# A change to a kernel

A Trainium2 kernel in raw Bass. Each change is traced through the code before it is run; then its result is given, and at the end why.

## The inputs

From the reference program:

~~~python
D_MODEL = 1024
BATCH = 1
SEQ = 256
DEPTH = 2
HEAD_DIM = 64
S5_WIDTH = D_MODEL // 4
S5_GROUP = 16
S5_GROUPS = S5_WIDTH // S5_GROUP
S5_STATE = 64
MOBA_WIDTH = 3 * D_MODEL // 8
MOBA_HEADS = MOBA_WIDTH // HEAD_DIM
GDN_WIDTH = 3 * D_MODEL // 8
GDN_HEADS = GDN_WIDTH // HEAD_DIM
MIX_WIDTH = S5_WIDTH + MOBA_WIDTH + GDN_WIDTH
IN_SIZES = (S5_WIDTH, MOBA_WIDTH, MOBA_WIDTH, MOBA_WIDTH,
            GDN_WIDTH, GDN_WIDTH, GDN_WIDTH, GDN_WIDTH, GDN_HEADS, GDN_HEADS)
IN_COLS = sum(IN_SIZES)
MOBA_BLOCK = 256
MOBA_TOPK = 3
MOBA_QBLOCK = 32
GDN_CHUNK = 64
CONV_WIDTH = 4
D_FF = 7 * D_MODEL // 2
N_EXPERTS = 8
TOP_K = 2
N_DENSE = (DEPTH + 1) // 2
N_MOE = DEPTH // 2
DEEPNORM_ALPHA = (2 * DEPTH) ** 0.25
DEEPNORM_BETA = (8 * DEPTH) ** -0.25
LN_EPS = 1e-5
RMS_EPS = 1e-6
kernel_name = "hymba_s5_moba_gdn_deepnorm_moe"
F32 = jnp.float32
~~~

The reference program's inputs, by name, type and shape:

~~~text
x: float32 [1, 256, 1024]
w_in: float32 [2, 1024, 2956]
w_out: float32 [2, 1024, 1024]
s5_lam_re: float32 [2, 16, 64]
s5_lam_im: float32 [2, 16, 64]
s5_log_dt: float32 [2, 16]
s5_b_re: float32 [2, 16, 64, 16]
s5_b_im: float32 [2, 16, 64, 16]
s5_c_re: float32 [2, 16, 16, 64]
s5_c_im: float32 [2, 16, 16, 64]
s5_d: float32 [2, 16, 16]
s5_glu_w: float32 [2, 256, 256]
s5_glu_b: float32 [2, 256]
gdn_conv_w: float32 [2, 4, 1152]
gdn_a_log: float32 [2, 6]
gdn_dt_bias: float32 [2, 6]
gdn_norm_w: float32 [2, 64]
ln1_g: float32 [2, 1024]
ln1_b: float32 [2, 1024]
ln2_g: float32 [2, 1024]
ln2_b: float32 [2, 1024]
ffn_w_gate: float32 [1, 1024, 3584]
ffn_w_up: float32 [1, 1024, 3584]
ffn_w_down: float32 [1, 3584, 1024]
moe_router: float32 [1, 1024, 8]
moe_w_gate: float32 [1, 8, 1024, 3584]
moe_w_up: float32 [1, 8, 1024, 3584]
moe_w_down: float32 [1, 8, 3584, 1024]
~~~

## The kernel

This version passes the check below. Parts that the changes do not touch are left out, as marked.

~~~python
from contextlib import ExitStack
import numpy as np
import concourse.bass as bass
from concourse import mybir
ALU = mybir.AluOpType
ACT = mybir.ActivationFunctionType
F32 = mybir.dt.float32
F32R = mybir.dt.float32r
I32 = mybir.dt.int32
AX_X = mybir.AxisListType.X
P = 128
D = 1024
T = 256
L = 2
NB = T // P
KT = D // P
S5W, MBW, GDW = 256, 384, 384
HD = 64
NH = 6
# ... lines 20 to 22 left out
FF = 3584
FC = FF // 512
# ... lines 25 to 32 left out
WIN = [(0, 512), (512, 512), (1024, 384), (1408, 512), (1920, 512), (2432, 524)]
SLOT = KT * 524
SLOTS = 4
PIECE = 2048
RAWS, PARTS = 7, 3
SEQ = [(w, 0, p) for w in "GU" for p in range(2)]
# ... lines 39 to 41 left out
AT = {key: r for r, key in enumerate(SEQ)}
NP = len(SEQ)
# ... lines 44 to 47 left out
C_REV = 128 * len(_names)
C_EPS6, C_EPS5, C_HPI, C_ONE = C_REV + 8, C_REV + 9, C_REV + 10, C_REV + 11
CW = C_REV + 12
# ... lines 51 to 78 left out
A_XT, A_SLOTS = 0, KT * T
# ... lines 80 to 83 left out
A_RAW = A_SLOTS
A_XS = A_RAW + RAWS * PIECE
A_HI = A_XS + 2 * D * NB
A_LO = A_HI + PARTS * PIECE
# ... lines 88 to 94 left out
O_DT, O_U, O_T, O_A, O_MM, O_LA = 0, 1536, 3072, 4608, 6144, 9216
O_SQ, O_RN, O_TG = 4608, 6144, 7680
O_SIG = 12032
O_QKV, O_Z = 0, 2304
O_UT, O_QKM, O_MV, O_CIN, O_Y, O_GW = 3072, 3584, 5120, 5888, 8224, 8736
O_KV, O_KG, O_KD, O_UP, O_WT, O_VP, O_O, O_ST = 3072, 4608, 5376, 6144, 6912, 7680, 8448, 3072
def build(nc, x_in, w_in, w_out, consts, params, s5_b, glu_w, ln, wg, wu, wd, mg, mu, md, out):
    ctx = ExitStack()
    with ctx:
# ... lines 104 to 106 left out
        def sem(name):
            sems[name] = ctx.enter_context(nc.semaphore(name))
            return sems[name]
# ... lines 110 to 114 left out
        xT = arena[:, A_XT:A_XT + KT * T].rearrange("p (k t) -> p k t", k=KT)
        cst = sb("cst", CW)
# ... lines 117 to 126 left out
        ps = ctx.enter_context(nc.psum_tensor("ps", [P, 8, 512], F32))
        def C(name, rows=slice(0, P)):
            return cst[rows, CO[name]:CO[name] + P]
        ident = C("ident")
# ... lines 131 to 144 left out
        ys = zf(O_Y, 512).rearrange("p (f t) -> p f t", f=2)
# ... lines 146 to 157 left out
        tg, dt_, U, Tm, A = by_pair(O_TG), by_pair(O_DT), by_pair(O_U), by_pair(O_T), by_pair(O_A)
# ... lines 159 to 167 left out
        S = zf(O_ST, 384).rearrange("p (j e) -> p j e", j=3)
        osq = up
        raw = [arena[:, A_RAW + PIECE * i:A_RAW + PIECE * (i + 1)] for i in range(RAWS)]
        hi = [parts(f"hi{i}", A_HI + PIECE * i, PIECE) for i in range(PARTS)]
        lo = [parts(f"lo{i}", A_LO + PIECE * i, PIECE) for i in range(PARTS)]
# ... lines 173 to 177 left out
        xg = [parts(f"xg{q}", A_XT + D * q, D) for q in range(2)]
# ... lines 179 to 185 left out
        xx, l1, beta, g_i, gsum = sm(24, 12), sm(36, 12), sm(48, 12), sm(60, 12), sm(72, 48)
# ... lines 187 to 189 left out
        nA = sm(244, 12)
# ... lines 191 to 193 left out
        def by_bh(t):
            return t.rearrange("p (r j b) -> p b j r", r=2, j=3)
        slot_loaded = [sem(f"slot_loaded_{s}") for s in range(SLOTS)]
        raw_loaded = [sem(f"raw_loaded_{s}") for s in range(RAWS)]
        hi_ready, lo_ready, piece_used = sem("hi_ready"), sem("lo_ready"), sem("piece_used")
# ... lines 199 to 204 stand in the diff
        phase_ready, c_ready = sem("phase_ready"), sem("c_ready")
        s5_params = sem("s5_params")
        bu_psum, bu_used, states_ready = sem("bu_psum"), sem("bu_used"), sem("states_ready")
        y_psum, y_sum, y_gelu, glu_psum, glu_sig = (sem(n) for n in ("y_psum", "y_sum", "y_gelu", "glu_psum",
                                                                      "glu_sig"))
        glu_bias = sem("glu_bias")
        sc_psum, sc_evac, sc_max, sc_exp, sc_norm = (sem(n) for n in ("sc_psum", "sc_evac", "sc_max", "sc_exp",
                                                                       "sc_norm"))
        pt_psum, pt_evac, pv_psum, pv_evac = (sem(n) for n in ("pt_psum", "pt_evac", "pv_psum", "pv_evac"))
        conv_done, silu_done, sq_done = sem("conv_done"), sem("silu_done"), sem("sq_done")
        nrm_psum, nrm_ln, nrm_ready, qk_ready = (sem(n) for n in ("nrm_psum", "nrm_ln", "nrm_ready", "qk_ready"))
        turned_back, turned, conv_v = sem("turned_back"), sem("turned"), sem("conv_v")
        m0_ready = sem("m0_ready")
        gate_in, gate_ln, gate_tanh, g_ready, tg_ready = (sem(n) for n in ("gate_in", "gate_ln", "gate_tanh",
                                                                            "g_ready", "tg_ready"))
        nA_exp = sem("nA_exp")
        gs_psum, gs_evac, gs_dve, gs_exp, kd_ready = (sem(n) for n in ("gs_psum", "gs_evac", "gs_dve", "gs_exp",
                                                                        "kd_ready"))
        gb_psum, gb_evac, dt_exp = sem("gb_psum"), sem("gb_evac"), sem("dt_exp")
        kv_psum, kv_evac = sem("kv_psum"), sem("kv_evac")
        kk_psum, la_ready, m_ready = sem("kk_psum"), sem("la_ready"), sem("m_ready")
        u_ready, t_psum, t_ready = sem("u_ready"), sem("t_psum"), sem("t_ready")
        a_psum, a_evac, xy_psum, xy_used = (sem(n) for n in ("a_psum", "a_evac", "xy_psum", "xy_used"))
        up_psum_, up_evac, w_psum, w_evac = (sem(n) for n in ("up_psum", "up_evac", "w_psum", "w_evac"))
        s_zero, ws_psum, qs_psum, vp_ready, su_psum, s_ready, qs_used = (
            sem(n) for n in ("s_zero", "ws_psum", "qs_psum", "vp_ready", "su_psum", "s_ready", "qs_used"))
        av_psum, o_ready, o_sq, o_ss, o_std, og_ready, zw_ready = (
            sem(n) for n in ("av_psum", "o_ready", "o_sq", "o_ss", "o_std", "og_ready", "zw_ready"))
        ot_psum, mix_ready = sem("ot_psum"), sem("mix_ready")
        res_psum, ln_var, ln_std = sem("res_psum"), sem("ln_var"), sem("ln_std")
        xs_hi, xs_lo = sem("xs_hi"), sem("xs_lo")
        gate_silu, h_ready, ht_psum, ht_hi, ht_lo, down_part = (
            sem(n) for n in ("gate_silu", "h_ready", "ht_psum", "ht_hi", "ht_lo", "down_part"))
        lg_psum, gate_exp_in, gate_exp, sel_ready, pos_psum, route_ready = (
            sem(n) for n in ("lg_psum", "gate_exp_in", "gate_exp", "sel_ready", "pos_psum", "route_ready"))
        pick_ready, pickt_psum, pickt_evac = (sem(n) for n in ("pick_ready", "pickt_psum", "pickt_evac"))
        xg_psum, xg_hi, xg_lo, ye_hi, ye_lo, sc_out, sc_added = (
            sem(n) for n in ("xg_psum", "xg_hi", "xg_lo", "ye_hi", "ye_lo", "scatter_psum", "scatter_added"))
        out_ready, out_stored = sem("out_ready"), sem("out_stored")
        dve_step, act_step, pool_step = sem("dve_step"), sem("act_step"), sem("pool_step")
        def at(i, each, n):
# ... lines 246 to 253 stand in the diff
            def __call__(self, ins):
                ins.then_inc(self.s, 1)
                self.n += 1
# ... lines 257 to 259 left out
            def then(self, ins):
                self(ins)
                self.wait()
# ... lines 263 to 281 left out
        def _(sp):
            def load_mixer(l):
                for c in range(8):
                    if c >= SLOTS:
                        sp.wait_ge(proj_psum, 13 * l + (2, 4, 6, 8)[c - SLOTS])
                    elif l and c < 3:
                        sp.wait_ge(lo_ready, (NP - 4, NP - 2, NP)[c])
                    elif l:
                        sp.wait_ge(piece_used, AT["U", FC - 1, 1] + 1)
                    dst, src = (slot_wide(c % SLOTS, WIN[c][1]), in_chunk(l, c)[0]) if c < 6 else \
                        (slot_tall(c % SLOTS), tall(w_out[l], c - 6))
                    sp.dma_start(dst, src).then_inc(slot_loaded[c % SLOTS], 16)
            def first_pieces(l, *w):
                for r in range(RAWS):
                    if r < 4:
                        sp.wait_ge(proj_psum, 13 * l + (10, 10, 13, 13)[r])
                    elif r < 6:
                        sp.wait_ge(wo_used, l + 1)
                    else:
                        sp.wait_ge(res_psum, 4 * (l + 1))
                    sp.dma_start(tiles_of(raw[r], r), piece(*w, r)).then_inc(raw_loaded[r], 16)
            def expert_weights(e):
                return [w[0, bass.ds(e, 1)].rearrange("one a b -> (one a) b") for w in (mg, mu, md)]
            def next_piece(i, r, *w):
                if r != RAWS + 1:
                    sp.wait_ge(lo_ready, at(i, NP, r - RAWS + 1 + (r == RAWS)))
                sp.dma_start(tiles_of(raw[r % RAWS], r % NP), piece(*w, r % NP)).then_inc(raw_loaded[r % RAWS], 16)
            def stream(first):
                with sp.Fori(first, first + NE - 1) as i:
                    own, following = expert_weights(i - first), expert_weights(i - (first - 1))
                    for r in range(RAWS, NP + RAWS):
# ... lines 313 to 318 stand in the diff
            dense = (wg[0], wu[0], wd[0])
            first_pieces(0, *dense)
            for r in range(RAWS, NP):
# ... lines 322 to 325 left out
            sp.wait_ge(route_ready, 1)
            most = sp.value_load(count_i[0:1, 0:1], min_val=0, max_val=T)
            with sp.If(most > P):
# ... lines 329 to 331 left out
            for b in range(NB):
                sp.wait_ge(out_ready, b + 1)
                sp.dma_start(out[0, b * P:(b + 1) * P, :], x[:, b, :]).then_inc(out_stored, 16)
            sp.wait_ge(out_stored, 16 * NB)
# ... lines 336 to 371 left out
        def turn_forward(eng, step, t):
# ... lines 373 to 378 left out
            step.then(tt(out_s[0], mt[0], mt[2], ALU.subtract))
            step(tt(mt[0], mt[3], cs, ALU.mult))
            step.then(tt(mt[2], mt[1], sn, ALU.mult))
            return tt(out_s[1], mt[0], mt[2], ALU.add)
# ... lines 383 to 390 stand in the diff
                if l:
                    pool.wait_ge(piece_used, NP)
# ... lines 393 to 411 left out
                pool.wait_ge(pt_psum, NH * (l + 1))
                pool.dma_start(lnrow, ln[2 * l].partition_broadcast(P)).then_inc(ln_loaded, 16)
                pool.wait_ge(la_ready, 6 * (l + 1))
                for v in range(1, 6):
# ... lines 416 to 418 left out
                    if v > 2:
                        pool.wait_ge(a_psum, 15 * l + 3 * (v - 2))
# ... lines 421 to 433 stand in the diff
        def _(act):
            af = nc.scalar.activation
            step = Order(act, act_step)
            def high_part(i, r):
                act.wait_ge(raw_loaded[r % RAWS], at(i, 16 * NP // RAWS, 16 * (r // RAWS + 1)))
                if i is not None or r >= PARTS:
                    act.wait_ge(piece_used, at(i, NP, r - PARTS + 1))
                af(hi[r % PARTS][:, :], raw[r % RAWS], ACT.Copy).then_inc(hi_ready, 1)
            def gathered(i):
                act.wait_ge(xg_psum, at(i, 2, 1))
                if i is None:
                    act.wait_ge(lg_psum, 1)
                else:
                    act.wait_ge(piece_used, at(i, NP, AT["U", FC - 1, 1] + 1))
                af(xg[0][:, :], ps[:, 2:4, :].rearrange("p a n -> p (a n)"), ACT.Copy).then_inc(xg_hi, 1)
# ... lines 449 to 455 stand in the diff
                        for c in range(2):
                            if c == 0:
                                act.wait_ge(down_part, i + 4)
                            else:
                                act.wait_ge(piece_used, at(i, NP, NP))
                            af(ye[0][:, 512 * c:512 * (c + 1)], ps[:, c, :], ACT.Copy).then_inc(ye_hi, 1)
                    if r + PARTS < NP:
                        high_part(i, r + PARTS)
                    elif more:
                        high_part(i + 1, r + PARTS - NP)
                    if (w, p) == ("G", 1):
                        act.wait_ge(piece_used, at(i, NP, r + 1))
                        if j:
# ... lines 469 to 478 stand in the diff
                        af(pickT[:, :], ps[:, 7, 0:T], ACT.Copy).then_inc(pickt_evac, 1)
                    if i is not None and r == AT["U", FC - 1, 1]:
                        gathered(i)
            for l in range(L):
                n_x = 2 * l
                for q in range(2):
                    act.wait_ge(xt_psum, 4 * n_x + q + 1)
                    af(xT[:, 2 * q:2 * q + 2, :], ps[:, q, :], ACT.Copy).then_inc(xt_act, 1)
                if l == 0:
# ... lines 488 to 494 stand in the diff
                        .then_inc(s5_sines, 1)
                def evac(n, *pairs):
                    act.wait_ge(proj_psum, 13 * l + n + 1)
                    for k, (dst, src) in enumerate(pairs):
                        ins = af(dst, src, ACT.Copy)
# ... lines 500 to 521 left out
                for b, bank in ((0, 5), (1, 2)):
                    act.wait_ge(proj_psum, 13 * l + 12 + b)
                    step(af(ab[:, b, :], ps[:, bank, 384:396], ACT.Copy))
                    af(zt[:, b, :], ps[:, bank, 0:384], ACT.Silu).then_inc(proj_evac, 1)
# ... lines 526 to 530 left out
                    act.wait_ge(conv_done, 2 * l + c + 1) if c < 2 else act.wait_ge(conv_v, l + 1)
                    af(qkv[:, 3 * c:3 * c + 3, :], qkv[:, 3 * c:3 * c + 3, :], ACT.Silu).then_inc(silu_done, 1)
                act.wait_ge(gate_in, l + 1)
# ... lines 534 to 544 stand in the diff
                    af(sig[:, f, :], ps[:, 6, f * T:(f + 1) * T], ACT.Tanh, bias=gbh[:, 2 * l + f:2 * l + f + 1],
                       scale=0.5).then_inc(glu_sig, 1)
                for h in range(NH):
                    act.wait_ge(pt_psum, NH * l + h + 1)
                    af(pT[:, h, :], ps[:, (7, 0)[h % 2], 0:384], ACT.Copy).then_inc(pt_evac, 1)
                act.wait_ge(gs_psum, l + 1)
                af(gsum, ps[:, 5, 0:48], ACT.Copy).then_inc(gs_evac, 1)
# ... lines 552 to 565 left out
                for q, bank in enumerate((4, 5, 2)):
                    act.wait_ge(kv_psum, 3 * l + q + 1)
                    dst = zf(O_KV + 512 * q, 512)
                    af(dst, ps[:, bank, :], ACT.Copy).then_inc(kv_evac, 1)
                for n in range(15):
# ... lines 571 to 574 left out
                    af(A[:, 4 * g:4 * g + 4, :], ps[:, (2, 5)[n % 2], :], ACT.Copy).then_inc(a_evac, 1)
                for q in range(2):
                    act.wait_ge(w_psum, 2 * l + q + 1)
                    af(wT[:, 2 * q:2 * q + 2 - q, :], ps[:, q, 0:512 - 256 * q], ACT.Copy).then_inc(w_evac, 1)
# ... lines 579 to 590 left out
                for r in range(PARTS):
                    high_part(None if l == 0 else 0, r)
                norm(2 * l)
                if l == 0:
                    for q in range(4):
                        act.wait_ge(xt_psum, 4 * (n_x + 1) + q + 1)
                        af(xs_x[0][:, 2 * q:2 * q + 2, :], ps[:, (4, 3, 6, 7)[q], :], ACT.Copy).then_inc(xs_hi, 1)
                    channel_mixer(None, False)
                    norm(1)
# ... lines 600 to 608 stand in the diff
            with act.Fori(0, NE - 1) as i:
                channel_mixer(i, True)
            channel_mixer(NE - 1, False)
            act.wait_ge(route_ready, 1)
            most = act.value_load(count_i[0:1, 0:1], min_val=0, max_val=T)
            with act.If(most > P):
                for r in range(PARTS):
# ... lines 616 to 619 left out
            for b in range(NB):
                act.wait_ge(ln_var, NB * 3 + b + 1)
                af(std[:, b:b + 1], mvar[:, 1:2], ACT.Sqrt, bias=cst[:, C_EPS5:C_EPS5 + 1]).then_inc(ln_std, 1)
        @block.vector
        def _(dve):
            v_ = nc.vector
            tt, ts, stt = v_.tensor_tensor, v_.tensor_scalar, v_.scalar_tensor_tensor
# ... lines 627 to 629 left out
            def s5_parameters():
                N = L * ST
# ... lines 632 to 648 left out
                stt(ahalf, half, -1.0, half, ALU.mult, ALU.max).then_inc(s5_reduced, 1)
# ... lines 650 to 680 left out
                ts(gbh[:, :], par[:, PO["gb"]:PO["gb"] + 4], 0.5, None, ALU.mult).then_inc(glu_bias, 1)
# ... lines 682 to 705 left out
            def s5_scan(l, t):
# ... lines 707 to 731 left out
                if t:
                    step.wait()
                    turn_forward(v_, step, 1).then_inc(states_ready, 1)
                    dve.wait_ge(states_ready, l + 1)
            def norm(n, banks, sum_of):
                for b in range(NB):
# ... lines 738 to 747 left out
                    v_.bn_aggr(mvar, stats).then_inc(ln_var, 1)
                    dve.wait_ge(ln_var, NB * n + b + 1)
                    step.then(stt(x[:, b, :], x[:, b, :], mvar[:, 0:1], lnrow[:, 0, :], ALU.subtract, ALU.mult))
                    dve.wait_ge(ln_std, NB * n + b + 1)
                    step.then(v_.reciprocal(rstd, std[:, b:b + 1]))
                    s_done = out_ready if n == 3 else x_ready
                    stt(x[:, b, :], x[:, b, :], rstd, lnrow[:, 1, :], ALU.mult, ALU.add).then_inc(s_done, 1)
                    dve.wait_ge(s_done, (0 if n == 3 else NB * n) + b + 1)
            def x_transposed(n, banks):
                for q in range(2, 4):
# ... lines 758 to 763 stand in the diff
            def pick_tokens(i):
                for b in range(NB):
                    where = pos[:, b, i:i + 1] if isinstance(i, int) else pos[:, b, bass.ds(i, 1)]
# ... lines 767 to 777 stand in the diff
                    elif more:
                        low_part(i + 1, r + PARTS - NP)
                for r in range(NP):
                    w, j, p = SEQ[r]
                    if (w, p) == ("U", 1):
                        dve.wait_ge(piece_used, at(i, NP, r + 1))
                        dve.wait_ge(gate_silu, at(i, FC, j + 1))
                        if j:
                            dve.wait_ge(ht_psum, at(i, FC, j))
                        tt(hh[:, 0:512 * nb], ps[:, 4 + nb:4 + 2 * nb, :].rearrange("p a n -> p (a n)"),
                           sg[:, 0:512 * nb], ALU.mult).then_inc(h_ready, 1)
                    if r == NP - 1 and i is not None:
                        for c in range(2):
                            dve.wait_ge(ye_hi, i * 2 + (c + 1))
                            half = slice(512 * c, 512 * (c + 1))
                            tt(ye[1][:, half], ps[:, c, :], ye[0][:, half].bitcast(F32), ALU.subtract)\
                                .then_inc(ye_lo, 1)
                        for k, bank in enumerate((2, 3, 7, 6)):
# ... lines 796 to 799 left out
                            xc = x[:, b, 512 * c:512 * (c + 1)]
                            stt(xc, ps[:, bank, :], comb[:, b, i:i + 1] if isinstance(i, int) else
                                comb[:, b, bass.ds(i, 1)], xc, ALU.mult, ALU.add).then_inc(sc_added, 1)
# ... lines 803 to 812 stand in the diff
                        dve.wait_ge(pickt_psum, i + 1)
                        pick_tokens(i + 1)
                    if i is not None and r == AT["D", FC - 2, 1]:
                        gathered(i)
# ... lines 817 to 829 stand in the diff
                for h in range(NH):
                    bank = (2, 3, 0, 1, 4, 5)[h]
                    dve.wait_ge(sc_psum, NH * l + h + 1)
                    step(stt(sc[:, h, 0:P], ps[:, bank, 0:P], SCALE, C("causal"), ALU.mult, ALU.add))
                    step(ts(sc[:, h, P:2 * P], ps[:, bank, P:2 * P], SCALE, None, ALU.mult))
                    stt(sc[:, h, 2 * P:3 * P], ps[:, bank, 2 * P:3 * P], SCALE, C("causal"), ALU.mult, ALU.add)\
                        .then_inc(sc_evac, 1)
                dve.wait_ge(sc_evac, NH * (l + 1))
                step.wait()
                step(v_.tensor_reduce(nmax[:, 0:6], sc[:, :, 0:P], AX_X, ALU.max))
                step.then(v_.tensor_reduce(nmax[:, 6:12], sc[:, :, P:3 * P], AX_X, ALU.max))
                ts(nmax, nmax, -1.0, None, ALU.mult).then_inc(sc_max, 1)
                s5_scan(l, 1)
                dve.wait_ge(sc_exp, 2 * NH * (l + 1))
# ... lines 844 to 849 left out
                for c in range(6):
                    if c % 2 == 0:
                        dve.wait_ge(proj_evac, 13 * l + 7 + c // 2)
                    step.then(ts(qkv[:, c, :], cin[:, c, 0:T], cw[:, c, 0:1], None, ALU.mult))
                    for w in range(1, 4):
                        ins = stt(qkv[:, c, :], cin[:, c, w:w + T], cw[:, c, w:w + 1], qkv[:, c, :],
                                  ALU.mult, ALU.add)
# ... lines 857 to 859 left out
                            step.then(ins)
                dve.wait_ge(proj_evac, 13 * (l + 1))
# ... lines 862 to 874 stand in the diff
                                  ps[:, 3, f * T:(f + 1) * T], ALU.mult, ALU.add)
                    if f:
# ... lines 877 to 882 stand in the diff
                dve.wait_ge(glu_sig, 2 * (l + 1))
                step.then(stt(sig, sig, 1.0, ys, ALU.add, ALU.mult))
                ts(xT[:, 0:2, :], sig, 0.5, None, ALU.mult).then_inc(mix_ready, 1)
                dve.wait_ge(pv_psum, l + 1)
                step(v_.tensor_copy(xT[:, 2:4, :], ps[:, 1, :]))
                v_.tensor_copy(xT[:, 4, :], ps[:, 4, 0:T]).then_inc(pv_evac, 1)
                dve.wait_ge(gs_evac, l + 1)
                step(ts(ngc, gsum[:, 0:12], -1.0, None, ALU.mult))
                tt(ekl, gsum[:, 12:24], gsum[:, 0:12], ALU.subtract).then_inc(gs_dve, 1)
                dve.wait_ge(nrm_ready, l + 1)
                step(stt(qkv[:, 0:3, :], qkv[:, 0:3, :], SCALE, rn[:, 0:3, :], ALU.mult, ALU.mult))
                tt(qkv[:, 3:6, :], qkv[:, 3:6, :], rn[:, 3:6, :], ALU.mult).then_inc(qk_ready, 1)
                for q, bank in enumerate((7, 0, 1)):
                    dve.wait_ge(gb_psum, 3 * l + q + 1)
                    tt(dt_[:, 4 * q:4 * q + 4, :], ps[:, bank, :].rearrange("p (i c) -> p i c", i=4),
                       C("negu").unsqueeze(1).to_broadcast([P, 4, P]), ALU.add).then_inc(gb_evac, 1)
# ... lines 899 to 901 left out
                for q, bank in enumerate((3, 6, 7, 0, 1, 4)):
# ... lines 903 to 911 left out
                    tt(U[:, ij, :], idb.to_broadcast([P, 2, P]), M[0][:, ij, :], ALU.subtract).then_inc(u_ready, 1)
                for g in range(3):
                    dve.wait_ge(t_psum, 3 * l + g + 1)
                    tt(Tm[:, 4 * g:4 * g + 4, :], idb.to_broadcast([P, 4, P]),
                       ps[:, (0, 1, 3)[g], :].rearrange("p (i c) -> p i c", i=4), ALU.subtract).then_inc(t_ready, 1)
# ... lines 917 to 928 left out
                v_.memset(S, 0.0).then_inc(s_zero, 1)
                for v in range(5):
                    for g in range(3):
# ... lines 932 to 938 left out
                        tt(U[:, i4, :], U[:, i4, :], ps[:, (4, 6, 7)[g], :].rearrange("p (i c) -> p i c", i=4),
                           ALU.subtract).then_inc(xy_used, 1)
                for b in range(NB):
                    dve.wait_ge(up_psum_, NB * l + b + 1)
                    v_.tensor_copy(up[:, b, :], ps[:, (2, 5)[b], 0:384]).then_inc(up_evac, 1)
# ... lines 944 to 947 left out
                for n in range(NC):
# ... lines 949 to 952 left out
                    tt(vp[rows, b, :], up[rows, b, :], ps[rows, 3, 0:384], ALU.subtract).then_inc(vp_ready, 1)
# ... lines 954 to 958 left out
                    tt(o[rows, b, :].rearrange("p (j r d) -> p j r d", j=3, r=2),
                       ps[rows, 4, 0:384].rearrange("p (j r d) -> p j r d", j=3, r=2),
                       by_bh(eg)[rows, b].unsqueeze(3).to_broadcast([64, 3, 2, HD]), ALU.mult).then_inc(qs_used, 1)
# ... lines 962 to 969 left out
                    if c:
                        dve.wait_ge(qs_used, NC * l + n + 1)
                        dve.wait_ge(av_psum, NB * l + b + 1)
                        tt(o[:, b, :], o[:, b, :], ps[:, 7, 0:384], ALU.add).then_inc(o_ready, 1)
# ... lines 974 to 980 left out
                    o3 = o[:, b, :].rearrange("p (h d) -> p h d", h=NH)
                    dve.wait_ge(o_sq, NB * l + b + 1)
                    v_.tensor_reduce(ss[:, 6 * b:6 * b + 6], osq[:, b, :].rearrange("p (h d) -> p h d", h=NH),
                                     AX_X, ALU.add).then_inc(o_ss, 1)
                    dve.wait_ge(o_std, NB * l + b + 1)
                    step.then(v_.reciprocal(rsum[:, 6 * b:6 * b + 6], ss[:, 6 * b:6 * b + 6]))
# ... lines 987 to 1011 stand in the diff
            m1, m2, ex, g1, g2 = (rt[:, 96 + 2 * k:98 + 2 * k] for k in (3, 4, 2, 5, 6))
            dif = rt[:, 98:100]
            rev = cst[:, C_REV:C_REV + NE].unsqueeze(1).to_broadcast([P, 2, NE])
            def b8(a):
                return a.unsqueeze(2).to_broadcast([P, 2, NE])
            dve.wait_ge(lg_psum, 1)
            step.then(v_.tensor_copy(lg, ps[:, 0, 0:16].rearrange("p (b e) -> p b e", b=2)))
            def first_max(src, m, one_hot):
                step.then(v_.tensor_reduce(m, src, AX_X, ALU.max))
                step.then(tt(t8, src, b8(m), ALU.is_equal))
# ... lines 1022 to 1027 left out
            tt(dif, m2, m1, ALU.subtract).then_inc(gate_exp_in, 1)
            tt(sel_, oh1, oh2, ALU.add).then_inc(sel_ready, 1)
# ... lines 1030 to 1035 left out
            for e0 in (0, NE):
                step(tt(comb[:, :, e0:e0 + NE], oh1, oh2, ALU.add))
            step(v_.memset(comb[:, :, 16:17], 0.0))
            step(v_.memset(pos[:, :, 16:17], -1.0))
            dve.wait_ge(sel_ready, 1)
            dve.wait_ge(pos_psum, 1)
            step.then(stt(t8, ps[:, 1, 0:16].rearrange("p (b e) -> p b e", b=2), 1000.0, sel_, ALU.add, ALU.mult))
            step(ts(pos[:, :, 0:NE], t8, -1000.0, None, ALU.add))
            step(ts(pos[:, :, NE:2 * NE], t8, -1000.0 - P, None, ALU.add))
            step.then(v_.tensor_reduce(m1[:, 0:1], ps[:, 1, 16:24], AX_X, ALU.max))
            v_.tensor_copy(count_i[:, 0:1], m1[:, 0:1]).then_inc(route_ready, 1)
            dve.wait_ge(route_ready, 1)
# ... lines 1048 to 1053 stand in the diff
            most = dve.value_load(count_i[0:1, 0:1], min_val=0, max_val=T)
            with dve.If(most > P):
                for r in range(PARTS):
                    low_part(NE, r)
# ... lines 1058 to 1060 left out
            norm(3, None, None)
        @block.tensor
        def _(pe):
# ... lines 1064 to 1081 stand in the diff
                             stop=(k == KT - 1))
                return ins
            def tokens(bank, n, w, c0, b):
                for k in range(KT):
                    ins = mm(ps[:, bank, 0:n], xT[:, k, b * P:(b + 1) * P], w[:, k, c0:c0 + n], start=(k == 0),
                             stop=(k == KT - 1))
                return ins
            PRODUCTS = ((0, hi), (1, hi), (0, lo))
            def gather(i, part):
                if part == 0:
# ... lines 1092 to 1109 stand in the diff
                    w, j, p = SEQ[r]
                    pe.wait_ge(lo_ready, at(i, NP, r + 1))
                    if (w, p) == ("G", 0):
                        if j == 0:
# ... lines 1114 to 1121 stand in the diff
                    if (w, p) == ("U", 0) and (j or i is not None):
                        pe.wait_ge(h_ready, at(i, FC, j))
                    if (w, p) == ("D", 0):
                        pe.wait_ge(ht_lo, at(i, FC, j + 1))
                    if w != "D":
                        bank = 4 if w == "G" else 4 + nb
                        for b in range(nb):
                            for k in range(4):
                                kk = 4 * p + k
                                for n, (a, part) in enumerate(PRODUCTS):
                                    ins = mm(ps[:, bank + b, :], tok[a][:, kk * nt + b * P:kk * nt + (b + 1) * P],
                                             tiles_of(part[r % PARTS], r)[:, k, :], start=(kk == 0 and n == 0),
                                             stop=(kk == KT - 1 and n == 2))
                    else:
                        for b in range(nb):
                            for c in range(2):
                                for q in range(2):
                                    h0 = 512 * b + P * (2 * p + q)
                                    for n, (a, part) in enumerate(PRODUCTS):
                                        ins = mm(ps[:, 2 * b + c, :], hT[j % 2][a][:, h0:h0 + P],
                                                 tiles_of(part[r % PARTS], r)[:, q, 512 * c:512 * (c + 1)],
                                                 start=(j == 0 and p == 0 and q == 0 and n == 0),
                                                 stop=(j == FC - 1 and p == 1 and q == 1 and n == 2))
# ... lines 1145 to 1152 stand in the diff
                                pe.wait_ge(sc_added, i * 4 + 1)
# ... lines 1154 to 1160 stand in the diff
                        continue
                    if r == AT["G", 1, 1]:
                        pe.wait_ge(sc_added, i * 4 + 1)
                        for b in range(NB):
                            ins = tr(ps[:, 7, b * P:(b + 1) * P], pick[:, b, :].bitcast(F32), ident)
                        ins.then_inc(pickt_psum, 1)
                    if r == AT["G", FC - 1, 1]:
                        gather(i, 0)
                    if r == AT["D", FC - 2, 1]:
                        gather(i, 1)
                if i is None:
                    return
                pe.wait_ge(pickt_evac, i + 1)
                pe.wait_ge(xg_lo, i + 2)
                pe.wait_ge(ht_lo, at(i, FC, FC))
                for k, bank in enumerate((2, 3, 7, 6)):
                    c, b = divmod(k, 2)
                    pe.wait_ge(ye_lo, i * 2 + (c + 1))
                    for part in range(2):
# ... lines 1180 to 1186 stand in the diff
                w = [slot_wide(c % SLOTS, WIN[c][1]) for c in range(len(WIN))]
                chunk(l, 0)
                features(4, 0, w[0], 0)
# ... lines 1190 to 1218 left out
                for h in range(NH):
                    bank = (2, 3, 0, 1, 4, 5)[h]
# ... lines 1221 to 1225 left out
                pe.wait_ge(sc_evac, NH * l + 2)
                s5_in(1)
                chunk(l, 4)
                pe.wait_ge(sc_evac, NH * l + 4)
# ... lines 1230 to 1234 left out
                pe.wait_ge(sc_evac, NH * (l + 1))
# ... lines 1236 to 1249 left out
                pe.wait_ge(y_gelu, l + 1)
# ... lines 1251 to 1257 left out
                for h in range(NH):
                    if h >= 2:
                        pe.wait_ge(pt_evac, NH * l + h - 1)
# ... lines 1261 to 1263 left out
                pe.wait_ge(pt_evac, NH * (l + 1))
                pe.wait_ge(proj_evac, 13 * l + 11)
                for h in range(NH):
                    j, rows = h // 2, slice(64 * (h % 2), 64 * (h % 2) + 64)
                    bank, c0 = ((1, 0), (1, T), (4, 0))[j]
# ... lines 1269 to 1274 left out
                pe.wait_ge(g_ready, l + 1)
# ... lines 1276 to 1363 left out
                for n in range(NC):
# ... lines 1365 to 1383 left out
                    if c:
# ... lines 1385 to 1390 left out
                        ins.then_inc(av_psum, 1)
# ... lines 1392 to 1401 left out
                for b in range(NB):
                    pe.wait_ge(og_ready, NB * l + b + 1)
                    for j in range(3):
                        ins = tr(ps[:, 3 + b, j * P:(j + 1) * P], o[:, b, j * P:(j + 1) * P], ident)
                    ins.then_inc(ot_psum, 1)
                    pe.wait_ge(mix_ready, 3 * l + 2 + b)
                    for c in range(2):
# ... lines 1409 to 1419 stand in the diff
            ins.then_inc(lg_psum, 1)
            pe.wait_ge(sel_ready, 1)
            sel_ = rt[:, 64:80]
            mm(ps[:, 1, 0:8], C("before"), sel_[:, 0:8], start=True, stop=True)
            mm(ps[:, 1, 8:16], C("ones"), sel_[:, 0:8], start=True, stop=False)
            mm(ps[:, 1, 8:16], C("before"), sel_[:, 8:16], start=False, stop=True)
            mm(ps[:, 1, 16:24], C("ones"), sel_[:, 0:8], start=True, stop=False)
            mm(ps[:, 1, 16:24], C("ones"), sel_[:, 8:16], start=False, stop=True).then_inc(pos_psum, 1)
# ... lines 1428 to 1439 left out
def kernel(x, w_in, w_out, s5_lam_re, s5_lam_im, s5_log_dt, s5_b_re, s5_b_im, s5_c_re, s5_c_im, s5_d, s5_glu_w,
# ... lines 1441 to 1448 left out
    G, N, Q = 16, 64, 16
# ... lines 1450 to 1486 left out
~~~

## The check

Each version is built for the chip and then run in the instruction-level simulator with its race detector on. The run must end, and the outputs must be finite and agree with the reference within bounds. A version can fail by a data race, a semaphore race, a deadlock, NaN or inf, wrong values, a read of memory that it has not written, or a refusal by the build. The simulator fills memory that was never written with NaN and refuses most reads of bytes that still belong to an earlier tile. The race detector takes semaphore waits and drains, with what follows from them, as order. Queue order serves between TensorE's matmuls and transposes, except in the row-tile case below; on another engine it does not order a compute instruction's write after an earlier compute instruction's read, whatever the distance. It also counts as data races, when nothing orders them, two engines on one PSUM bank and 32-partition quadrant, reads included; two matmuls from different row tiles of one tiling mode into one bank and quadrant; and two Pool instructions in which different Q7 cores both read or both write the same 16 partitions, the cores being counted from each operand's start partition. A wait on an engine's compute instruction covers its earlier compute instructions. Most reads of SBUF or PSUM bytes last written under another tensor's name are refused, padding included.

## Change 1, to the kernel above

~~~diff
--- before.py
+++ after.py
@@ -199,6 +199,7 @@
         wo_used = sem("wo_used")
         x_loaded, cst_loaded, par_loaded, b_loaded, glu_loaded, ln_loaded = (
             sem(n) for n in ("x_loaded", "cst_loaded", "par_loaded", "b_loaded", "glu_loaded", "ln_loaded"))
+        ident_loaded, tail_loaded = sem("ident_loaded"), sem("tail_loaded")
         x_ready, xt_psum, xt_act, xt_dve = (sem(n) for n in ("x_ready", "xt_psum", "xt_act", "xt_dve"))
         proj_psum, proj_evac = sem("proj_psum"), sem("proj_evac")
         s5_step, s5_reduced, s5_sines = sem("s5_step"), sem("s5_reduced"), sem("s5_sines")
@@ -246,8 +247,9 @@
             return n if i is None else i * each + (each + n)
         def blocks_of(i):
             return NB if i is None else 1
-        def after_transposes(i):
-            return [AT["U", 0, 1] if i is None else AT["G", 1, 0]] + [AT["D", j - 1, 0] for j in range(1, FC)]
+        AFTER_H = [AT["G", 1, 0]] + [AT["D", j - 1, 0] for j in range(1, FC)]
+        def h_bank(i, j):
+            return 6 if i is not None else 4 if j else 0
         class Order:
             def __init__(self, eng, s):
                 self.eng, self.s, self.n = eng, s, 0
@@ -313,6 +315,7 @@
                         next_piece(i, r, *(own if r < NP else following))
                 for r in range(RAWS, NP):
                     next_piece(first + NE - 1, r, *expert_weights(NE - 1))
+            sp.dma_start(ident, consts[:, 0:P]).then_inc(ident_loaded, 16)
             sp.dma_start(x[:, 0, :], x_in[0, 0:P, :]).then_inc(x_loaded, 16)
             sp.dma_start(x[:, 1, :], x_in[0, P:T, :]).then_inc(x_loaded, 16)
             load_mixer(0)
@@ -383,8 +386,10 @@
         @block.gpsimd
         def _(pool):
             step = Order(pool, pool_step)
-            pool.dma_start(cst[:, :], consts).then_inc(cst_loaded, 16)
+            pool.dma_start(cst[:, C_REV:CW], consts[:, C_REV:CW]).then_inc(tail_loaded, 16)
             pool.dma_start(par[:, :], params).then_inc(par_loaded, 16)
+            pool.wait_ge(slot_loaded[0], 16)
+            pool.dma_start(cst[:, P:C_REV], consts[:, P:C_REV]).then_inc(cst_loaded, 16)
             pool.dma_start(b_pad, s5_b[0]).then_inc(b_loaded, 16)
             pool.dma_start(gw, glu_w[0]).then_inc(glu_loaded, 16)
             for l in range(L):
@@ -421,13 +426,17 @@
                     pool.tensor_tensor(M[v % 2], LA[:, :, 1, :],
                                        C(f"lv{v}").unsqueeze(1).to_broadcast([P, 12, P]), ALU.mult)\
                         .then_inc(m_ready, 1)
+                pool.wait_ge(av_psum, NB * (l + 1))
+                for r in range(PARTS):
+                    pool.wait_ge(hi_ready, (0, NP)[l] + r + 1)
+                    pool.tensor_tensor(lo[r][:, :], raw[r], hi[r][:, :].bitcast(F32), ALU.subtract).then_inc(lo_ready, 1)
                 pool.wait_ge(x_ready, 2 * NB * l + NB)
                 if l == 0:
                     pool.wait_ge(s5_params, 1)
                     phase_table(pool, step, 1)
                     pool.wait_ge(phase_ready, 2)
                 pool.dma_start(lnrow, ln[2 * l + 1].partition_broadcast(P)).then_inc(ln_loaded, 16)
-            pool.wait_ge(xt_psum, 16)
+            pool.wait_ge(xt_psum, 20)
             pool.wait_ge(xs_lo, 4 + NB)
             pool.tensor_scalar(x, x, ALPHA, None, ALU.mult).then_inc(sc_added, 1)
         @block.scalar
@@ -449,7 +458,6 @@
             def channel_mixer(i, more):
                 nb = blocks_of(i)
                 hT = hT_d if i is None else hT_e
-                after_tr = after_transposes(i)
                 for r in range(NP):
                     w, j, p = SEQ[r]
                     if r == NP - 1 and i is not None:
@@ -469,10 +477,10 @@
                             act.wait_ge(h_ready, at(i, FC, j))
                         af(sg[:, 0:512 * nb], ps[:, 4:4 + nb, :].rearrange("p a n -> p (a n)"),
                            ACT.Silu).then_inc(gate_silu, 1)
-                    if r in after_tr:
-                        j = after_tr.index(r)
+                    if r in AFTER_H:
+                        j = AFTER_H.index(r)
                         act.wait_ge(ht_psum, at(i, FC, j + 1))
-                        src = ps[:, 4:6, :].rearrange("p a n -> p (a n)") if i is None else ps[:, 6, :]
+                        src = ps[:, h_bank(i, j):h_bank(i, j) + nb, :].rearrange("p a n -> p (a n)")
                         af(hT[j % 2][0][:, :], src, ACT.Copy).then_inc(ht_hi, 1)
                     if i is not None and r == AT["G", 1, 1]:
                         act.wait_ge(pickt_psum, i + 1)
@@ -488,7 +496,7 @@
                     act.wait_ge(par_loaded, 16)
                     af(s5s[:, 0:16], par[:, PO["ldt"]:PO["ldt"] + 16], ACT.Exp).then_inc(s5_step, 1)
                     af(nA, par[:, PO["alog"]:PO["alog"] + 12], ACT.Exp).then_inc(nA_exp, 1)
-                    act.wait_ge(cst_loaded, 16)
+                    act.wait_ge(tail_loaded, 16)
                     act.wait_ge(s5_reduced, 1)
                     af(s5s[:, 32:48], s5s[:, 64:80], ACT.Sin).then_inc(s5_sines, 1)
                     af(s5s[:, 48:64], s5s[:, 80:96], ACT.Sin, bias=cst[:, C_HPI:C_HPI + 1], scale=-1.0)\
@@ -534,11 +542,11 @@
                 af(l1, l1, ACT.Exp, scale=-1.0).then_inc(gate_ln, 1)
                 act.wait_ge(gate_ln, 2 * l + 1)
                 af(l1, l1, ACT.Ln, bias=cst[:, C_ONE:C_ONE + 1]).then_inc(gate_ln, 1)
+                act.wait_ge(y_sum, l + 1)
+                af(ys, ys, ACT.Gelu_apprx_tanh).then_inc(y_gelu, 1)
                 act.wait_ge(proj_evac, 13 * (l + 1))
                 af(by_bh(beta), ab[:, :, 6:12].rearrange("p b (j r) -> p b j r", j=3), ACT.Tanh, scale=0.5)\
                     .then_inc(gate_tanh, 1)
-                act.wait_ge(y_sum, l + 1)
-                af(ys, ys, ACT.Gelu_apprx_tanh).then_inc(y_gelu, 1)
                 act.wait_ge(glu_psum, l + 1)
                 act.wait_ge(glu_bias, 1)
                 for f in range(2):
@@ -600,9 +608,11 @@
             for b in range(NB):
                 act.wait_ge(x_ready, 2 * NB + b + 1)
                 af(xs[0][:, b * D:(b + 1) * D], x[:, b, :], ACT.Copy).then_inc(xs_hi, 1)
-            for q in range(2):
-                act.wait_ge(xt_psum, 12 + q + 1)
-                af(xT[:, 2 * q:2 * q + 2, :], ps[:, (4, 3)[q], :], ACT.Copy).then_inc(xt_act, 1)
+                for q in range(4 - 2 * b):
+                    act.wait_ge(xt_psum, 12 + 4 * b + q + 1)
+                    af(xT[:, 2 * q:2 * q + 2, b * P:(b + 1) * P],
+                       ps[:, (4, 3, 6, 7)[q], :].rearrange("p (k t) -> p k t", k=2)[:, :, b * P:(b + 1) * P],
+                       ACT.Copy).then_inc(xt_act, 1)
             act.wait_ge(gate_exp_in, 1)
             af(rt[:, 100:102], rt[:, 98:100], ACT.Exp).then_inc(gate_exp, 1)
             gathered(None)
@@ -758,6 +768,8 @@
                     dve.wait_ge(xt_psum, 4 * n + q + 1)
                     v_.tensor_copy(xT[:, 2 * q:2 * q + 2, :], ps[:, banks[q], :]).then_inc(xt_dve, 1)
             def low_part(i, r):
+                if i is None and r == PARTS:
+                    dve.wait_ge(lo_ready, PARTS)
                 dve.wait_ge(hi_ready, at(i, NP, r + 1))
                 tt(lo[r % PARTS][:, :], raw[r % RAWS], hi[r % PARTS][:, :].bitcast(F32), ALU.subtract)\
                     .then_inc(lo_ready, 1)
@@ -767,11 +779,11 @@
                     ts(pick[:, b, :], C("iota"), where, None, ALU.is_equal).then_inc(pick_ready, 1)
             def gathered(i):
                 dve.wait_ge(xg_psum, at(i, 2, 2))
-                v_.tensor_copy(xg[1][:, :], ps[:, 2:4, :].rearrange("p a n -> p (a n)")).then_inc(xg_lo, 1)
+                bank = 6 if i is None else 2
+                v_.tensor_copy(xg[1][:, :], ps[:, bank:bank + 2, :].rearrange("p a n -> p (a n)")).then_inc(xg_lo, 1)
             def channel_mixer(i, more):
                 nb = blocks_of(i)
                 hT = hT_d if i is None else hT_e
-                after_tr = after_transposes(i)
                 def low_ahead(r):
                     if r + PARTS < NP:
                         low_part(i, r + PARTS)
@@ -803,10 +815,10 @@
                         dve.wait_ge(sc_added, i * 4 + 5)
                     else:
                         low_ahead(r)
-                    if r in after_tr:
-                        j = after_tr.index(r)
+                    if r in AFTER_H:
+                        j = AFTER_H.index(r)
                         dve.wait_ge(ht_hi, at(i, FC, j + 1))
-                        src = ps[:, 4:6, :].rearrange("p a n -> p (a n)") if i is None else ps[:, 6, :]
+                        src = ps[:, h_bank(i, j):h_bank(i, j) + nb, :].rearrange("p a n -> p (a n)")
                         tt(hT[j % 2][1][:, :], src, hT[j % 2][0][:, :].bitcast(F32), ALU.subtract)\
                             .then_inc(ht_lo, 1)
                     if i is not None and r == AT["G", 1, 1]:
@@ -817,13 +829,13 @@
             for l in range(L):
                 x_transposed(2 * l, (0, 1, 6, 7))
                 if l == 0:
-                    dve.wait_ge(cst_loaded, 16)
                     dve.wait_ge(par_loaded, 16)
                     s5_parameters()
                     phase_table(v_, step, 0)
                     dve.wait_ge(phase_ready, 1)
                 else:
                     dve.wait_ge(phase_ready, 2)
+                dve.wait_ge(cst_loaded, 16)
                 c_padded(l)
                 step(v_.memset(cin[:, :, 0:3], 0.0))
                 s5_scan(l, 0)
@@ -862,13 +874,6 @@
                 x3 = xx.rearrange("p (b h) -> p b h", b=2)
                 step.then(tt(x3, ab[:, :, 0:6], pc("dtb", l, NH).unsqueeze(1).to_broadcast([P, 2, NH]), ALU.add))
                 stt(l1, xx, -1.0, xx, ALU.mult, ALU.max).then_inc(gate_in, 1)
-                dve.wait_ge(gate_ln, 2 * (l + 1))
-                step.then(stt(xx, xx, 0.0, l1, ALU.max, ALU.add))
-                na = nA[:, NH * l:NH * (l + 1)].unsqueeze(1).to_broadcast([P, 2, NH])
-                step.then(tt(x3, x3, na, ALU.mult))
-                v_.tensor_copy(by_bh(g_i), xx.rearrange("p (b j r) -> p b j r", b=2, j=3)).then_inc(g_ready, 1)
-                dve.wait_ge(gate_tanh, l + 1)
-                step(ts(beta, beta, 0.5, 0.5, ALU.mult, ALU.add))
                 dve.wait_ge(y_psum, l + 1)
                 for f in range(2):
                     stt_out = stt(ys[:, f, :], uT[:, f, :], par[:, PO["d"] + 2 * l + f:PO["d"] + 2 * l + f + 1],
@@ -877,6 +882,13 @@
                         stt_out.then_inc(y_sum, 1)
                     else:
                         step.then(stt_out)
+                dve.wait_ge(gate_ln, 2 * (l + 1))
+                step.then(stt(xx, xx, 0.0, l1, ALU.max, ALU.add))
+                na = nA[:, NH * l:NH * (l + 1)].unsqueeze(1).to_broadcast([P, 2, NH])
+                step.then(tt(x3, x3, na, ALU.mult))
+                v_.tensor_copy(by_bh(g_i), xx.rearrange("p (b j r) -> p b j r", b=2, j=3)).then_inc(g_ready, 1)
+                dve.wait_ge(gate_tanh, l + 1)
+                step(ts(beta, beta, 0.5, 0.5, ALU.mult, ALU.add))
                 dve.wait_ge(g_ready, l + 1)
                 tt(tg, C("cum").unsqueeze(1).to_broadcast([P, 12, P]), g_i.unsqueeze(2).to_broadcast([P, 12, P]),
                    ALU.mult).then_inc(tg_ready, 1)
@@ -987,25 +999,24 @@
                     step.then(tt(o3, o3, rsum[:, 6 * b:6 * b + 6].unsqueeze(2).to_broadcast([P, NH, HD]), ALU.mult))
                     tt(o[:, b, :], o[:, b, :], zt[:, b, :], ALU.mult).then_inc(og_ready, 1)
                 mixed(1)
-                low_part(None if l == 0 else 0, 0)
                 norm(2 * l, (0, 1, 2, 5), lambda q: dve.wait_ge(res_psum, 4 * l + q + 1))
                 if l == 0:
                     for q in range(4):
                         dve.wait_ge(xs_hi, q + 1)
                         tt(xs_x[1][:, 2 * q:2 * q + 2, :], ps[:, (4, 3, 6, 7)[q], :].rearrange("p (k t) -> p k t", k=2),
                            xs_x[0][:, 2 * q:2 * q + 2, :].bitcast(F32), ALU.subtract).then_inc(xs_lo, 1)
-                    low_part(None, 1)
-                    low_part(None, 2)
                     channel_mixer(None, False)
                     norm(1, (0, 1, 2, 3), lambda q: dve.wait_ge(down_part, q + 1) if q < 3 else
                          dve.wait_ge(piece_used, NP))
-            x_transposed(3, (4, 3, 6, 7))
+            for q in range(2, 4):
+                dve.wait_ge(xt_psum, 16 + q + 1)
+                v_.tensor_copy(xT[:, 2 * q:2 * q + 2, P:T],
+                               ps[:, (4, 3, 6, 7)[q], :].rearrange("p (k t) -> p k t", k=2)[:, :, P:T])\
+                    .then_inc(xt_dve, 1)
             for b in range(NB):
                 dve.wait_ge(xs_hi, 4 + b + 1)
                 tt(xs[1][:, b * D:(b + 1) * D], x[:, b, :], xs[0][:, b * D:(b + 1) * D].bitcast(F32),
                    ALU.subtract).then_inc(xs_lo, 1)
-            low_part(0, 1)
-            low_part(0, 2)
             def r8(a, n=16):
                 return rt[:, a:a + n].rearrange("p (b e) -> p b e", b=2)
             lg, t8, oh1, oh2, sel_, l2 = (r8(16 * k) for k in range(6))
@@ -1048,6 +1059,7 @@
             pick_tokens(0)
             gathered(None)
             dve.wait_ge(sc_added, 1)
+            dve.wait_ge(lo_ready, NP + PARTS)
             with dve.Fori(0, NE - 1) as i:
                 channel_mixer(i, True)
             channel_mixer(NE - 1, False)
@@ -1064,18 +1076,18 @@
             mm, tr = nc.tensor.matmul, nc.tensor.transpose
             def chunk(l, c):
                 pe.wait_ge(slot_loaded[c % SLOTS], 16 * (2 * l + c // SLOTS + 1))
-            def transpose_x(n, banks):
-                for b in range(NB):
+            def transpose_x(n, banks, blocks=range(NB)):
+                for b in blocks:
                     if n:
                         pe.wait_ge(x_ready, NB * (n - 1) + b + 1)
                     for k in range(KT):
                         c0 = (k % 2) * T + b * P
                         ins = tr(ps[:, banks[k // 2], c0:c0 + P], x[:, b, k * P:(k + 1) * P], ident)
-                        if b and k % 2:
+                        if (b or n == 3) and k % 2:
                             ins.then_inc(xt_psum, 1)
-                if n != 1:
-                    pe.wait_ge(xt_act, 2 * (n + 1 - (n > 1)))
-                    pe.wait_ge(xt_dve, 2 * (n + 1 - (n > 1)))
+                if n in (0, 2):
+                    pe.wait_ge(xt_act, n + 2)
+                    pe.wait_ge(xt_dve, n + 2)
             def features(bank, col, w, c0, last=None):
                 for k in range(KT):
                     ins = mm(ps[:, bank, col:col + T], w[:, k, c0:c0 + P], xT[:, k, :], start=(k == 0),
@@ -1092,18 +1104,18 @@
                     pe.wait_ge(pick_ready, at(i, 2, 2))
                     if i is not None:
                         pe.wait_ge(sc_added, i * 4 + 1)
-                else:
+                elif i is not None:
                     pe.wait_ge(xg_hi, at(i, 1, 1))
+                bank = 6 if i is None and part else 2
                 for k in range(KT):
                     for b in range(NB):
-                        ins = mm(ps[:, 2 + k // 4, (k % 4) * P:(k % 4 + 1) * P],
+                        ins = mm(ps[:, bank + k // 4, (k % 4) * P:(k % 4 + 1) * P],
                                  xs[part][:, b * D + k * P:b * D + (k + 1) * P], pick[:, b, :],
                                  start=(b == 0), stop=(b == NB - 1))
                 ins.then_inc(xg_psum, 1)
             def channel_mixer(i):
                 nb = blocks_of(i)
                 hT = hT_d if i is None else hT_e
-                after_tr = after_transposes(i)
                 tok = xs if i is None else xg
                 nt = T if i is None else P
                 for r in range(NP):
@@ -1114,8 +1126,9 @@
                             if i is None:
                                 pe.wait_ge(xs_lo, 4)
                             else:
+                                pe.wait_ge(xg_hi, i + 1)
                                 pe.wait_ge(xg_lo, i + 1)
-                        elif i is None:
+                        elif i is None and j > 1:
                             pe.wait_ge(ht_lo, j)
                         if j or i is not None:
                             pe.wait_ge(gate_silu, at(i, FC, j))
@@ -1145,8 +1158,8 @@
                                 if j == FC - 1 and p == 1 and (b, c) != (nb - 1, 1):
                                     ins.then_inc(down_part, 1)
                     ins.then_inc(piece_used, 1)
-                    if r in after_tr:
-                        j = after_tr.index(r)
+                    if r in AFTER_H:
+                        j = AFTER_H.index(r)
                         pe.wait_ge(h_ready, at(i, FC, j + 1))
                         if i is not None:
                             if j == 0:
@@ -1154,7 +1167,7 @@
                             pe.wait_ge(ht_lo, at(i, FC, j))
                         for b in range(nb):
                             for q in range(4):
-                                ins = tr(ps[:, (4 if i is None else 6) + b, q * P:(q + 1) * P],
+                                ins = tr(ps[:, h_bank(i, j) + b, q * P:(q + 1) * P],
                                          hh[:, 512 * b + q * P:512 * b + (q + 1) * P], ident)
                         ins.then_inc(ht_psum, 1)
                     if i is None:
@@ -1180,7 +1193,7 @@
                         ins = mm(ps[:, bank, :], pickT[:, b * P:(b + 1) * P], ye[part][:, 512 * c:512 * (c + 1)],
                                  start=(part == 0), stop=(part == 1))
                     ins.then_inc(sc_out, 1)
-            pe.wait_ge(cst_loaded, 16)
+            pe.wait_ge(ident_loaded, 16)
             pe.wait_ge(x_loaded, 32)
             for l in range(L):
                 transpose_x(2 * l, (0, 1, 6, 7))
@@ -1409,11 +1422,15 @@
                         for k in range(5, 8):
                             ins = project(k, 2 * b + c, False, k == 7)
                         ins.then_inc(res_psum, 1)
-                transpose_x(2 * l + 1, (4, 3, 6, 7))
                 if l == 0:
+                    transpose_x(1, (4, 3, 6, 7))
                     channel_mixer(None)
             rw = par[:, PO["router"]:PO["router"] + KT * NE].rearrange("p (k e) -> p k e", k=KT)
             for b in range(NB):
+                transpose_x(3, (4, 3, 6, 7), (b,))
+                pe.wait_ge(xt_act, (8, 10)[b])
+                if b:
+                    pe.wait_ge(xt_dve, 6)
                 for k in range(KT):
                     ins = mm(ps[:, 0, NE * b:NE * (b + 1)], xT[:, k, b * P:(b + 1) * P], rw[:, k, :],
                              start=(k == 0), stop=(k == KT - 1))
~~~

### Trace

1. Hunks in order.
- Two semaphores, `ident_loaded` and `tail_loaded`.
- `AFTER_H` and `h_bank`: the dense hidden transposes for j=0 move to banks 0 and 1, after piece G,1,0.
- SP loads `ident`; Pool loads the tail, then columns P to C_REV after `slot_loaded[0]`.
- Pool computes the first three `lo` pieces of each mixer and increments `lo_ready`; the x scaling waits `xt_psum` 20.
- ACT: new `src` banks, `tail_loaded`, Gelu ahead of the beta Tanh, block-wise xT copies.
- DVE: `low_part` waits for Pool, `gathered(None)` reads banks 6 and 7, `cst_loaded` wait moved, gate work after `ys`, four `low_part` calls removed, `xT` copy of block 1 only, a `lo_ready` wait before the loop.
- PE: per-block `transpose_x(3)`, `gather` banks, moved `xg_hi` wait, `j > 1`, `ident_loaded`, router waits.

2. Constants: can a reader get ahead of the pieces? The three ranges 0:P, P:C_REV, C_REV:CW cover cst without overlap. PE's first reader is the x transpose, which needs only `ident` and waits `ident_loaded` 16. ACT reads C_HPI after `tail_loaded` 16. DVE waits `cst_loaded` before `c_padded`, scan, attention masks and the rest. PE's later constants follow DVE results, such as `tg_ready`; Pool's `lv` reads follow `la_ready`. That `ident` is the first of the names, and that the bodies of `s5_parameters` and `phase_table` read nothing in the middle range, rests on lines left out; nothing printed contradicts it. Pool's wait for slot 0 cannot confuse two loads: the second load of slot 0 (c=4) waits `proj_psum` 2, after PE has waited for the first.

3. Pool's `lo` pieces: operands are SBUF, legal for Pool. For l=0 Pool waits `hi_ready` 1, 2, 3, for l=1 NP+1 to NP+3. ACT's `high_part` waited `raw_loaded`, so raw and hi are both written. Do mixed increments spoil `lo_ready`? Dense: Pool makes 1 to 3, DVE waits 3 before its r=3, so 4 is DVE's. At l=1, Pool waits `av_psum` 4, made by PE after its dense mixer waited `lo_ready` NP; so DVE's NP precede Pool's NP+1. DVE then waits NP+3 before `channel_mixer(0)`. Each value has one maker. SP's reload of raw[0] (r=7) waits `lo_ready` 2, so Pool has read it.

4. Does Pool overwrite live mixer bytes? A_XT..A_SLOTS is 2048 floats, A_XS 16384, A_HI 20480, A_LO 26624 to 32768. The slots end at 2048 + 4*4192 = 18816. The base lines 80 to 83 are left out. `O_U` spans 1536 to 3072 while `O_Z` spans 2304 to 3072, and zt lives from its Silu to the last gate while U is rewritten between them; so the pair arrays and the zf arrays need separate bases. Suppose the pair zone starts at 18816: hi covers its 1664 to 7808 (U, Tm, A, part of M), lo covers 7808 upward (M, LA, sig, which ends at 12544), then the start of qkv if the zf zone follows. PE is the last reader of these but sig, up to the A product that raises `av_psum`; DVE's M and sig reads precede `vp_ready`, which precedes it too. zt, o and osq would lie beyond lo. The reverse order would put o (8448 to 9216) under lo[0], where the last og work follows `av_psum`; but it would also put zt under ACT's hi[0], written right after ACT's o work in the passing kernel. The printed lines therefore favour the harmless layout, without proving it. This stays the largest uncertainty.

5. Pool progress: `av_psum` 2 depends on none of Pool's later work, and `hi_ready` 3 needs only raw loads and ACT. Pool's following `x_ready` wait and second lnrow load only start later. DVE needs the first lnrow, issued before. The second phase table, needed in layer 1, still comes. No cycle.

6. Dense transposes: at r=4 PE does G,1,0 in banks 4 and 5 after `gate_silu` 1, then waits `h_ready` 1 and writes banks 0 and 1. Their former readers, norm 0 on DVE, precede the x transposes. ACT waits `ht_psum` 1, DVE waits `ht_hi` 1, so their reads do not meet. D,0,0 overwrites bank 0 only after `ht_lo` 1. For h1, `h_ready` 2 implies the Silu of G1 has read banks 4 and 5; G,2,0 waits `ht_lo` 2 because `j > 1`. The last j=6 follows the same pattern. At r=4 ACT's `high_part(7)` needs `piece_used` 5, available before the transposes. hT's other half was last read by D,j-2, ahead of the transposes in PE order. Closed.

7. Block transposes: `xt_psum` totals 4+4+4+8 = 20, matching Pool. ACT waits 13 to 16 for block 0 and 17, 18 for block 1; DVE waits 19, 20. `xt_act` reaches 4 after n=2, then 8 and 10; `xt_dve` 4, then 6. PE's waits 8, 10 and 6 match, and n+2 gives 2 and 4. Bank conflict on block 1? PE writes banks 4, 3, 6, 7 only after `xt_act` 8, when ACT has read block 0. Each bank is finished before its odd-k increment, and consumers use one bank each.

8. Router bank 0 for block 0 runs while DVE may still normalise block 1. Norm banks are 0, 1 for block 0 and 2, 5 for block 1; `x_ready` 5 follows the reads of block 0. The exact norm reads are left out, but `res_psum` per 2b+c fits. The second router group's start clears bits, not data, as the Trainium skill's PSUM page says, so block 0's finished logits survive. xT columns 0:P and P:T are disjoint between PE and ACT.

9. `gathered(None)`: PE writes part 0 to banks 2, 3 and part 1 to 6, 7. Readers of 6, 7 were covered by `xt_act` 10 and `xt_dve` 6. DVE's `pick_ready` 2 follows its `xs_lo` work, so both xs halves are ready. ACT reads 2, 3 while PE writes 6, 7: different banks. The expert G,0,0 now waits both `xg_hi` i+1 and `xg_lo` i+1, before bank 6 is reused. Closed.

10. Reorder: ACT's Gelu waits `y_sum`, raised by DVE after `gate_in` and `y_psum`. PE raises `y_psum` before its `y_gelu` wait, which comes ahead of its `g_ready` wait. DVE then waits `gate_ln`, which ACT has raised before Gelu, and `gate_tanh`, after it. The write to xx follows ACT's Ln, and l1 is read after it. No cycle.

11. `low_part` for dense r=3 overwrites lo[0] after `hi_ready` 4, which followed `piece_used` 1. At l=1 Pool's lo[0] follows PE's dense reads through `av_psum`. The removed DVE calls are fully replaced.

12. Weighing: no certain fault appears. The riskiest new access is Pool's write of lo during the last gate work, held by `pool.wait_ge(av_psum, NB * (l + 1))` and `hi_ready`; the unseen layout leaves a possible data race. The forecast is a pass.

Verdict before the run: it passes the check (chance of passing: 77 in 100).

### Result

The version passed the check.

## Why change 1 passed

A near version failed with a data race:

~~~text
RaceCondition: Single-core race (core 0)
READ(xg0_67) without proper synchronization with prior op WRITE(xg0_67) which is Activation instruction #261, but this READ is only synchronized with Activation instructions through #260.
Prior Instruction I-1803 : ACT Activation wait:S[lg_psum]>=1 out=[dt.float32r@xg0_67_set:[[1024, 128], [1, 1024]]] in=[dt.float32@ps_set+1024:[[4096, 128], [1, 1024]], 0, 1, 0] func=ActivationFunctionType.Copy  update:S[xg_hi]++1
[cut]
~~~

From that version to this one:

~~~diff
--- before.py
+++ after.py
@@ -1127,4 +1127,5 @@
                                 pe.wait_ge(xs_lo, 4)
                             else:
+                                pe.wait_ge(xg_hi, i + 1)
                                 pe.wait_ge(xg_lo, i + 1)
                         elif i is None and j > 1:
~~~

The delicate point is the first expert's read of `xg[0]`. ACT writes it in `gathered(None)` (`af(xg[0][:, :], ...).then_inc(xg_hi, 1)`). Formerly PE's second gather for the first expert, `gather(None, 1)`, waited for `xg_hi`, because it reused banks 2 and 3; that wait also ordered the later matmuls after ACT. The change sends that gather to banks 6 and 7 and drops its wait (`elif i is not None:`). `xg_lo` cannot stand in: DVE waits `xg_psum` 2 and copies banks 6 and 7 into `xg[1]`, without waiting for ACT. What keeps it right is `pe.wait_ge(xg_hi, i + 1)` before G,0,0, which is 1 for expert 0. Later experts are also covered by `gather(i, 1)`, which waits `xg_hi` i+2.

The near version differs only by that line. Its message names ACT #261, the Copy waiting `lg_psum` and raising `xg_hi`, as the write of `xg0_67`; the reader is covered only through #260. The reader is cut off; likely it is PE's first expert matmul. The rule comes from the check's statement and the message: the detector needs a chain of waits or drains that covers the write itself.

On a chip. No chip run of this version is shown, and a pass in the simulator leaves that open.

The trace in hindsight. The forecast was right. Step 9 came closest: it quoted both waits, but tied them to "before bank 6 is reused". The deciding hazard is PE's read of `xg[0]` in SBUF after ACT's write, which the trace never named; step 12 ranked Pool's `lo` write as riskiest instead.

Step 1 is false: "four `low_part` calls removed". The diff removes five: one for piece 0, two with `None`, two with `0`. They run six times over both layers, matching Pool's 2 x 3.

Steps 2, 4, 8 and 10 rested partly on left-out lines, and step 4 guessed the zone order. The pass settles that its possible data race was not reported in the simulator; it does not establish that layout.

To carry over. When a gather moves to other PSUM banks and its wait is dropped, check which later SBUF reads that wait also ordered, since another engine's semaphore for the companion buffer does not cover them when that engine has not itself waited for the write.
